# A change to a kernel

A Trainium2 kernel in raw Bass. Each change is traced through the code before it is run; then its result is given, and at the end why.

## The inputs

From the reference program:

~~~python
D_MODEL = 1024
BATCH = 1
SEQ = 256
DEPTH = 1
M_HEADS = 4
M_HEAD_DIM = D_MODEL // (2 * M_HEADS)
M_CHUNK = 64
CONV_W = 4
A_HEADS = 8
A_KV_GROUPS = 2
A_HPG = A_HEADS // A_KV_GROUPS
A_HEAD_DIM = D_MODEL // (2 * A_HEADS)
CMP_BLOCK = 32
CMP_STRIDE = 16
SEL_BLOCK = 64
SEL_TOP_N = 16
WINDOW = 512
Q_BLOCK = 128
FORCED_BONUS = 1e3
NUM_BUCKETS = 32
MAX_DISTANCE = 128
N_EXPERTS = 32
TOP_K = 4
D_EXPERT = D_MODEL
SWIGLU_LIMIT = 7.0
SWIGLU_ALPHA = 1.702
EXPERT_ROWS = 128
EPS = 1e-6
D_MIX = M_HEADS * M_HEAD_DIM + A_HEADS * A_HEAD_DIM
SPLIT_SIZES = (
    M_HEADS * M_HEAD_DIM,
    M_HEADS * M_HEAD_DIM,
    M_HEADS * M_HEAD_DIM,
    M_HEADS * M_HEAD_DIM,
    M_HEADS,
    M_HEADS,
    A_HEADS * A_HEAD_DIM,
    A_KV_GROUPS * A_HEAD_DIM,
    A_KV_GROUPS * A_HEAD_DIM,
    A_KV_GROUPS * A_HEAD_DIM,
    A_KV_GROUPS * A_HEAD_DIM,
    A_KV_GROUPS * A_HEAD_DIM,
    A_KV_GROUPS * A_HEAD_DIM,
    A_HEADS * 3,
)
D_IN = sum(SPLIT_SIZES)
IDX_DIM = 64
def setup_inputs(seed=0):
    out = dict(first_inputs(seed))
    for name, value in second_inputs(seed + 1).items():
        if name != "x":
            out[name + "_2"] = value
    return out
def setup_inputs(seed=0):
    import zlib
    import numpy as np
    out = dict(_drawn_inputs(seed))
    spreads = {}
    factors = {'g_post_ffn': 4.075,
     'pos_cmp_k': 200.0,
     'b_router': 4.311,
     'b_up': 8.0,
     'b_down': 8.0,
     'ada_b_2': 8.0,
     'q_norm_g_2': 8.0,
     'k_norm_g_2': 8.0,
     'idx_k_ln_g_2': 83.279,
     'idx_k_ln_b_2': 200.0,
     'conv_b_2': 8.0,
     'd_skip_2': 5.772,
     'ssm_norm_g_2': 3.676,
     'a_log_2': 29.384}
    for name, (base, spread) in spreads.items():
        noise = np.random.default_rng([zlib.crc32(name.encode()), seed]).standard_normal(out[name].shape)
        drawn = base * np.exp(spread * noise) if base else spread * noise
        out[name] = jnp.asarray(drawn.astype(out[name].dtype))
    for name, factor in factors.items():
        out[name] = (out[name] * factor).astype(out[name].dtype)
    return out
~~~

## The kernel

This version passes the check below. Parts that the changes do not touch are left out, as marked.

~~~python
import itertools
import math
from contextlib import ExitStack, nullcontext
import numpy as np
import concourse.bass as bass
from concourse import mybir
F32 = mybir.dt.float32
F32R = mybir.dt.float32r
BF16 = mybir.dt.bfloat16
I32 = mybir.dt.int32
ALU = mybir.AluOpType
ACT = mybir.ActivationFunctionType
AX = mybir.AxisListType
P = 128
SEQ = 256
TT = SEQ // P
D = 1024
# ... lines 18 to 21 left out
AH, AD = 8, 64
CMP_BLOCK, CMP_STRIDE = 32, 16
NCMP = (SEQ - CMP_BLOCK) // CMP_STRIDE + 1
NBUCKET, MAXDIST = 32, 128
NE, TOPK = 32, 4
# ... lines 27 to 33 left out
SH, SP, SG, SN = 32, 64, 4, 128
# ... lines 35 to 45 left out
C_ID, C_ONES, C_TRI, C_TRIS, C_ZERO, C_CM, C_CMT, C_IOTA = (i * P for i in range(8))
# ... lines 47 to 53 left out
C_W = C_SUM4 + 32
# ... lines 55 to 69 left out
    for at, rot in ((C_FREQ, ROT), (C_FREQ + ROT // 2, IROT)):
# ... lines 71 to 91 left out
    for name, (at, n) in rows.items():
# ... lines 93 to 140 left out
class Steps:
# ... lines 142 to 145 left out
    def link(self, eng, ins):
        self.n += 1
        ins.then_inc(self.order, 1)
        eng.wait_ge(self.order, self.n)
    def done(self, eng, ins, sem):
        n = self.counts.get(sem.name, 0) + 1
        self.counts[sem.name] = n
        ins.then_inc(sem, 1)
        eng.wait_ge(sem, n)
def two_layers(nc, A, cst_in, c32_in, out):
    with ExitStack() as ctx:
        sems = {}
        def sb(name, shape, dt=F32, at=ctx):
            return at.enter_context(nc.sbuf_tensor(name, shape, dt))
        def sm(name):
            if name not in sems:
                sems[name] = nc.alloc_semaphore(name)
            return sems[name]
# ... lines 164 to 166 left out
        ps = ctx.enter_context(nc.psum_tensor("ps", [P, 8, 512], F32))
        cst = sb("cst", [P, C_W])
# ... lines 169 to 172 left out
        rstd = sb("rstd", [P, SEQ])
# ... lines 174 to 179 left out
        idn = cst[:, C_ID:C_ID + P]
        ones = cst[:, C_ONES:C_ONES + P]
# ... lines 182 to 189 left out
        ROWS, TOTAL = 96, SEQ * TOPK
        y_dram = nc.dram_tensor("y_dram", (TOTAL + ROWS, D), F32).ap()
        V = Steps(sm("dve_order"))
# ... lines 193 to 200 left out
        def load_slab(sp, n, spec, stream=""):
# ... lines 202 to 231 left out
        def columns_by_tokens(pe, n, bank, src=None, first=True, last=True):
# ... lines 233 to 239 left out
        def half_slab(pe, n, j2, bank, src, come=None):
# ... lines 241 to 269 left out
        def norm_squares(act, src, sq, tiles, after=None):
# ... lines 271 to 274 left out
        def norm_sums(pe, sq, bank, signal, ready, first, per=1):
# ... lines 276 to 347 left out
        with nc.Block() as block:
            @block.sync
            def _(sp):
                sp.dma_start(xtok, A["x"].rearrange("(t p) d -> p t d", p=P)).then_inc(sm("x_in"), 16)
# ... lines 352 to 354 left out
            def _(pool):
                n = N_OF["in", "kv"]
                pool.wait_ge(sm(f"slab_ready{n % len(slots)}"), slab_count(SLABS1, n))
                pool.dma_start(bgate[:], bass.AP(A["b_gates"].tensor, 0, [[0, P], [1, 8]])).then_inc(sm("small_in"), 16)
                for par in range(2):
                    at = slice(64 * par, 64 * par + 64)
                    every = bass.ds(par, CMP_BLOCK // 2, step=2)
                    for dst, name in ((wck, "w_cmp_k"), (wcv, "w_cmp_v")):
                        pool.dma_start(dst[at, :, :], A[name][every].rearrange("l d e -> d l e")).then_inc(sm("small_in"), 16)
                pool.wait_ge(sm("cst_in"), 16)
                pool.dma_start(y_dram[0:TOTAL, :].rearrange("(p a) d -> p a d", p=P),
                               cst[:, 0:D].unsqueeze(1).to_broadcast([P, TOTAL // P, D])).then_inc(sm("rows_filled"), 16)
                pool.dma_start(wr[:], A["w_router"].rearrange("(k p) e -> p k e", p=P)).then_inc(sm("router_in"), 16)
                pool.dma_start(br[:], A["b_router"]).then_inc(sm("router_in"), 16)
# ... lines 369 to 372 left out
            def _(act):
                act.dma_start(cst[:], cst_in).then_inc(sm("cst_in"), 16)
                for rows, where in ((rows1, R1), (rows2, R2), (rows3, R3)):
                    for vec, (at, n) in where.items():
                        act.dma_start(rows[at:at + n, :], A[vec]).then_inc(sm("rows_in"), 16)
                for kind, name in enumerate(("pos_cmp_k", "pos_cmp_v")):
                    for par in range(2):
                        at = 72 + CMP_BLOCK // 2 * kind
                        act.dma_start(rows2[at:at + CMP_BLOCK // 2, 64 * par:64 * par + 64],
                                      A[name][bass.ds(par, CMP_BLOCK // 2, step=2)]).then_inc(sm("rows_in"), 16)
                act.dma_start(relb[:], A["rel_bias"]).then_inc(sm("c32_in"), 16)
# ... lines 384 to 429 left out
                def exps(u):
                    b, t = UNITS[u]
                    act.wait_ge(sm("logits_ready"), u + 1)
                    L = L1 if t else L0
                    for sl in range(AH):
                        ins = act.activation(L[:, sl, :], L[:, sl, :], ACT.Exp, bias=nmax[:, b, t, sl:sl + 1],
# ... lines 436 to 469 left out
                for h in range(MH):
                    act.activation(LM1[:, h, :], LM1[:, h, :], ACT.Exp, bias=nM[:, 1, h:h + 1])
                    ins = act.activation(LM0[:, h, :], LM0[:, h, :], ACT.Exp, bias=nM[:, 0, h:h + 1])
# ... lines 473 to 507 left out
            def _(pe):
# ... lines 509 to 544 left out
                def turn(u, first, last):
                    for r in range(first, last):
                        dst = ps[:, TURN_BANK[u][r], :]
                        for i in range(4):
# ... lines 549 to 551 left out
                            else:
                                b, t, s, q = ROUNDS[u][r]
                                L = L1 if t else L0
# ... lines 555 to 708 left out
            def _(dve):
                f = gt[:, :, MH:8]
                def logits(u):
# ... lines 712 to 716 left out
                    L = L1 if t else L0
# ... lines 718 to 721 left out
                def probs(u):
                    b, t = UNITS[u]
                    L = L1 if t else L0
# ... lines 725 to 732 left out
                def conv(m, h):
                    dve.wait_ge(sm("in_taken"), 7 + 2 * m + h)
                    for j in (2 * h, 2 * h + 1):
                        dst = qkT[:, 4 * m + j, :]
                        V.link(dve, dve.tensor_scalar(dst, zc[:, j, 0:SEQ], col("conv_qk", 4 * m + j), None, ALU.mult))
                        for tap in range(1, 4):
                            ins = dve.scalar_tensor_tensor(dst, zc[:, j, tap:tap + SEQ], col("conv_qk", 8 * tap + 4 * m + j),
# ... lines 740 to 742 left out
                            else:
                                V.link(dve, ins)
# ... lines 745 to 761 left out
                for k in range(KT):
                    dve.scalar_tensor_tensor(hT[:, k, :], xT[:, k, :], gain[:, k:k + 1], rstd[:], ALU.mult, ALU.mult)\
# ... lines 764 to 767 left out
                for swapped in range(2):
                    if swapped:
                        dve.wait_ge(sm("kvx_in"), 64)
                    for kind in range(2):
                        for par in range(2):
                            half = slice(64 * par, 64 * par + 64)
# ... lines 774 to 789 left out
                for g in range(2):
                    V.link(dve, dve.tensor_copy(kcm[:, g, :], ps[:, 7, g * NCMP:(g + 1) * NCMP]))
                    ins = dve.tensor_copy(vcm[:, g, :], ps[0:NCMP, 7, AD * (g + 1):AD * (g + 2)])
                    (V.done(dve, ins, sm("kcm_ready")) if g else V.link(dve, ins))
# ... lines 794 to 801 left out
                V.link(dve, dve.tensor_tensor(LM1, spread, cst[:, C_ZERO:C_ZERO + SEQ].unsqueeze(1)
                                              .to_broadcast([P, MH, SEQ]), ALU.add))
                V.done(dve, dve.tensor_tensor(LM0, spread[:, :, 0:P], cst[:, C_CM:C_CM + P].unsqueeze(1)
# ... lines 805 to 815 left out
                for par in range(2):
                    heads = slice(4 * par, 4 * par + 4)
# ... lines 818 to 820 left out
                    ins = dve.scalar_tensor_tensor(Lc[:, 1, heads, :], sc[:, 1], AD ** -0.5,
                                                   TB[:, heads, bass.ds(31, NCMP, step=16)], ALU.mult, ALU.add)
                    (V.done(dve, ins, sm("c_copied")) if par else V.link(dve, ins))
# ... lines 824 to 829 left out
                for t in range(TT):
                    ok = cst[:, C_VALC + t * NCMP:C_VALC + (t + 1) * NCMP].unsqueeze(1).to_broadcast([P, AH, NCMP])
# ... lines 832 to 837 left out
                    ins = dve.tensor_tensor(Lc[:, t], Lc[:, t], esum[:, 2, t, :].unsqueeze(2)
                                            .to_broadcast([P, AH, NCMP]), ALU.mult)
                    (V.done(dve, ins, sm("pc_ready")) if t == TT - 1 else V.link(dve, ins))
# ... lines 841 to 868 left out
        PER = -(-SEQ // ROWS)
        UPS, DOWNS = 8, 4
        EXPERT_SEMS = ("b3_in router_in h2_turned h2t_ready routed sel_ready counted count_ready places_summed "
                       "gate_ready gate_turned gt_ready b_part b_rest h2l_ready router_logits router_exp hot_ready "
# ... lines 873 to 879 stand in the diff
        gT = wr[0:NE].rearrange("p k e -> p (k e)")
        moe = ctx.enter_context(ExitStack())
        raw_more = sb("raw_more", [P, 2, 2 * D], at=moe)
        raw = [half for slot in slots for half in (slot[:, 0:4].rearrange("p k n -> p (k n)"), slot[:, 4:8].rearrange("p k n -> p (k n)"))] \
# ... lines 884 to 895 stand in the diff
        def load_down(sp, e, d, sem):
            src = A["w_down"][bass.ds(e, 1), 2 * d * P:2 * (d + 1) * P, :].rearrange("a (f p) n -> p (a f) n", p=P)
            sp.dma_start(raw[UPS + d].rearrange("p (f n) -> p f n", f=2), src).then_inc(sem, 16)
        with ExitStack() as pe_:
            h2h = sb("h2h", [P, TT, D], F32R, at=pe_)
            h2l = sb("h2l", [P, TT, D], F32R, at=pe_)
            hot = sb("hot", [P, TT, TOTAL], F32R, at=pe_)
            row_id = sb("row_id", [P, TOTAL], at=pe_)
            gate = sb("gate", [P, TT, NE], at=pe_)
# ... lines 905 to 908 left out
            sel = sb("sel", [P, TT, NE], at=pe_)
            place = sb("place", [P, TT, NE], at=pe_)
            place4 = sb("place4", [P, TT, 8], at=pe_)
            mine = row_id[:, 0:TT * TOPK * NE].rearrange("p (t j e) -> p t j e", t=TT, j=TOPK)
# ... lines 913 to 919 left out
            last_slab = {n % len(slots): n for n in range(len(SLABS1))}
            two = lambda a, i: a[:, 2 * i:2 * i + 2, :].rearrange("p k t -> p (k t)")
            with nc.Block() as block:
                @block.sync
# ... lines 924 to 930 stand in the diff
                        load_down(sp, 0, d, sm(f"raw_in{UPS + d}"))
                    for n, slot in sorted((n, slot) for slot, n in last_slab.items()):
                        sp.wait_ge(sm("slab_used"), n + 1)
                        for j in (2 * slot, 2 * slot + 1):
# ... lines 935 to 943 left out
                def _(pe):
# ... lines 945 to 968 left out
                    def turn(t):
                        for k in range(KT):
                            mm = pe.transpose(ps[:, 2 * t + k // 4, (k % 4) * P:(k % 4 + 1) * P],
                                              hT[:, k, t * P:(t + 1) * P], idn)
# ... lines 973 to 976 left out
                    for t in range(TT):
                        dst = ps[:, 4, SEQ + t * NE:SEQ + (t + 1) * NE]
                        pe.matmul(dst, parts[:, t * P:(t + 1) * P], cst[:, C_SEL3:C_SEL3 + NE], start=True, stop=False)
                        mm = pe.matmul(dst, cst[0:1, C_ONES:C_ONES + P], br[:], start=False, stop=True)
# ... lines 981 to 984 left out
                    for t in range(TT):
                        mm = pe.matmul(ps[0:NE, 6, SEQ:SEQ + 1], sel[:, t, :], cst[:, C_ONES:C_ONES + 1],
                                       start=(t == 0), stop=(t == TT - 1))
                    mm.then_inc(sm("counted"), 1)
                    tris = cst[:, C_TRIS:C_TRIS + P]
                    here = [ps[:, 5, t * NE:(t + 1) * NE] for t in range(TT)]
                    pe.matmul(here[0], tris, sel[:, 0, :], start=True, stop=False)
                    pe.wait_ge(sm("count_ready"), 1)
                    before = cnt.to_broadcast([NE, P])
                    pe.matmul(here[0], before, cst[0:NE, C_TRIS:C_TRIS + NE], start=False, stop=True)
                    pe.matmul(here[1], tris, sel[:, 1, :], start=True, stop=False)
# ... lines 996 to 1004 stand in the diff
                            ks = range(4 * group, 4 * group + 4)
                            for t in range(TT):
                                pe.wait_ge(sm("h2l_ready"), TT)
                                pe.wait_ge(sm("hot_ready"), 2 * h + t + 1)
# ... lines 1009 to 1019 left out
                    for t in range(TT):
                        mm = pe.transpose(ps[0:NE, 6, t * P:(t + 1) * P], gate[:, t, :], idn)
# ... lines 1022 to 1024 left out
                    pe.matmul(ps[:, 4, 0:24], mrows[:], cst[0:96, C_SUM4:C_SUM4 + 24], start=True, stop=True)\
                        .then_inc(sm("mod_turned"), 1)
                @block.scalar
                def _(act):
                    S.done(act, act.activation(rstd[:, 0:1], cst[:, C_ONES:C_ONES + 1], ACT.Sqrt), sm("root_there"))
# ... lines 1030 to 1061 left out
                    for n in range(2 * KT):
                        act.wait_ge(sm("rows_picked"), n + 1)
                        h, k = divmod(n, KT)
                        if n in (9, 15):
                            at = slice(0, 2 * NE if n == 9 else NE)
# ... lines 1067 to 1069 left out
                               sm("rows_copied"))
                @block.vector
                def _(dve):
                    V.done(dve, dve.tensor_tensor(gain[:], mod[:, 16:24], colv("g_post_mix"), ALU.mult), sm("gain_ready"))
# ... lines 1074 to 1080 stand in the diff
                    norm_rstd(dve, 4, (sm("x_summed"), 2))
                    both = rstd[:].unsqueeze(1).to_broadcast([P, 2, SEQ])
                    for i in range(KT // 2):
                        pair = slice(2 * i, 2 * i + 2)
# ... lines 1085 to 1089 left out
                    for k in range(KT):
                        dve.scalar_tensor_tensor(hT[:, k, :], xT[:, k, :], gain[:, k:k + 1], rstd[:], ALU.mult, ALU.mult)\
# ... lines 1092 to 1096 left out
                    for t in range(TT):
                        V.link(dve, dve.max(top[:, t, :], lg[:, t, 0:NE]))
                        V.link(dve, dve.memset(top[:, t, TOPK:], -2e38))
                        V.link(dve, dve.match_replace(rep[:, t, :], top[:, t, :], lg[:, t, :], -3e38))
                    V.done(dve, dve.tensor_single_scalar(sel[:], rep[:, :, 0:NE], -3e38, ALU.is_equal), sm("sel_ready"))
# ... lines 1102 to 1110 left out
                    V.link(dve, dve.scalar_tensor_tensor(place[:], ps[:, 5, 0:TT * NE].rearrange("p (t e) -> p t e", t=TT), 1.0,
                                                         sel[:], ALU.add, ALU.mult))
                    for t in range(TT):
                        V.link(dve, dve.max(place4[:, t, :], place[:, t, :]))
                    V.link(dve, dve.tensor_scalar(place4[:], place4[:], 1.0, None, ALU.subtract))
                    for h in range(2):
                        at = slice(512 * h, 512 * h + 512)
                        for t in range(TT):
                            V.link(dve, dve.tensor_scalar(hot[:, t, at], row_id[:, at], place4[:, t, 0:1], None, ALU.is_equal))
                            for j in range(1, TOPK):
                                ins = dve.scalar_tensor_tensor(hot[:, t, at], row_id[:, at], place4[:, t, j:j + 1],
                                                               hot[:, t, at].bitcast(F32), ALU.is_equal, ALU.add)
                                (V.done(dve, ins, sm("hot_ready")) if j == TOPK - 1 else V.link(dve, ins))
# ... lines 1124 to 1128 left out
                    V.link(dve, dve.tensor_tensor(rep[:, :, 0:NE], rep[:, :, 0:NE], sel[:], ALU.mult))
                    V.link(dve, dve.tensor_reduce(gsum, rep[:, :, 0:NE], AX.X, ALU.add))
                    V.link(dve, dve.reciprocal(gsum, gsum))
                    V.done(dve, dve.tensor_tensor(gate[:], rep[:, :, 0:NE], gsum.unsqueeze(2)
                                                  .to_broadcast([P, TT, NE]), ALU.mult), sm("gate_ready"))
# ... lines 1134 to 1143 stand in the diff
                        for j in range(TOPK):
                            V.link(dve, dve.scalar_tensor_tensor(mine[:, t, j, :], place[:, t, :], place4[:, t, j:j + 1],
# ... lines 1146 to 1151 stand in the diff
                    dve.wait_ge(sm("mod_turned"), 3)
                    V.link(dve, dve.tensor_tensor(mod2[:], ps[:, 4, 0:24], colv("ada_b_2"), ALU.add))
        xg = sb("xg", [P, KT, ROWS], at=moe)
        one3 = sb("one3", [3 * NE, 32], BF16, at=moe)
        gl = sb("gl", [P, 3, 256], at=moe)
        li = sb("li", [P, 3, 256], at=moe)
        sg = sb("sg", [P, 3, 256], at=moe)
        aT = sb("aT", [P, KT, ROWS], at=moe)
        ye = sb("ye", [P, 3, 256], at=moe)
        got = sb("got", [P, TT, 3, D], at=moe)
# ... lines 1162 to 1167 stand in the diff
        PLACES = (3, 2, 1, 0)
        BUFFER = {3: 0, 2: 1, 1: 2, 0: 0}
        def flagged(eng):
            return eng.If(eng.value_load(flag[0:1, 0:1], min_val=0, max_val=1))
        with nc.Block() as block:
            s = lambda tag, name: sm(tag + name)
            @block.sync
            def _(sp):
# ... lines 1176 to 1189 left out
                with flagged(sp):
                    sp.wait_ge(s("", "down_used"), NE * DOWNS)
                    with sp.Fori(0, NE) as e:
                        for r in range(PER):
                            n = e * PER + r
                            for k in range(UPS):
                                load_up(sp, e, k, s("more_", f"raw_in{k}"))
                            sp.wait_ge(s("more_", "up_used"), n * UPS + UPS)
                            for d in range(DOWNS):
                                load_down(sp, e, d, s("more_", f"raw_in{UPS + d}"))
                    sp.wait_ge(s("more_", "down_used"), NE * PER * DOWNS)
# ... lines 1201 to 1204 left out
            def _(pool):
                def fetch(tag, j):
                    for t in range(TT):
                        pool.indirect_dma_start(got[:, t, BUFFER[j], :], None, y_dram[0:TOTAL, :],
# ... lines 1209 to 1215 stand in the diff
                with flagged(pool):
                    pool.wait_ge(s("", "added"), TT * TOPK)
                    pool.wait_ge(s("more_", "ye_stored"), 32 * NE * PER)
                    for j in PLACES:
                        if j == 0:
                            pool.wait_ge(s("more_", "added"), TT)
                        fetch("more_", j)
            @block.tensor
            def _(pe):
# ... lines 1225 to 1240 left out
                def turn(tag, n):
                    pe.wait_ge(s(tag, "act_ready"), n + 1)
                    for u in range(3):
                        for c in range(2):
                            b = 2 * u + c
                            mm = pe.transpose(ps[:, 3 + b // 4, (b % 4) * P:(b % 4 + 1) * P], gl[:, u, c * P:(c + 1) * P], idn)
                    mm.then_inc(s(tag, "act_turned"), 1)
                def down(tag, n):
                    pe.wait_ge(s(tag, "aT_ready"), n * 2 + 2)
                    pe.wait_ge(s(tag, "ye_copied"), n + 1)
                    for f in range(KT):
                        if f % 2 == 0:
                            pe.wait_ge(s(tag, f"raw_in{UPS + f // 2}"), n * 16 + 16)
                        w = raw[UPS + f // 2][:, (f % 2) * D:(f % 2 + 1) * D]
                        for u in range(3):
                            for q, _, block_of, part in TILES[u]:
                                mm = pe.matmul(ps[32 * q:32 * q + 32, 5 + u, 0:256], aT[:, f, 32 * block_of:32 * block_of + 32],
# ... lines 1258 to 1269 stand in the diff
                    pe.wait_ge(s("", "lin_ready"), i + 1)
# ... lines 1271 to 1288 stand in the diff
                        mm = pe.matmul(sums[:, k, t * P:(t + 1) * P], acc[:, t, k * P:(k + 1) * P], diag[:, t, :],
                                       start=True, stop=True)
                    if k % 2 == 1:
                        mm.then_inc(sm("sum_turned"), 1)
                norm_sums(pe, sq, 0, "x_summed", "sq_ready", KT)
            @block.scalar
            def _(act):
                def start_of(e, r):
                    return act.value_load(first_row[0:1, bass.ds(e + r * (NE + 1), 1)], min_val=0, max_val=TOTAL)
                def rows(tag, e, r):
                    act.activation(one3[:], sel3[:, bass.ds(e, 1)].to_broadcast([3 * NE, 32]), ACT.Copy)\
                        .then_inc(s(tag, "xg_ready"), 1)
                    act.activation(xg[:], xsel[:, :, bass.ds(start_of(e, r), ROWS)], ACT.Copy).then_inc(s(tag, "xg_ready"), 1)
                def sigmoid(tag, n):
                    act.wait_ge(s(tag, "glu_ready"), n + 1)
                    act.activation(sg[:], gl[:], ACT.Sigmoid, scale=ALPHA).then_inc(s(tag, "sig_ready"), 1)
                def turned(tag, n):
                    act.wait_ge(s(tag, "act_turned"), n + 1)
                    flat = bank2(3)[:, 0:6 * P].rearrange("p (b t) -> p b t", b=6)
                    act.activation(aT[:, 0:6, :], flat[:, :, 0:ROWS], ACT.Copy).then_inc(s(tag, "aT_ready"), 1)
                    act.activation(aT[:, 6:8, :].rearrange("p c (u t) -> p u c t", u=3),
                                   flat[:, :, ROWS:].rearrange("p (u c) t -> p u c t", u=3), ACT.Copy)\
                        .then_inc(s(tag, "aT_ready"), 1)
                def store(tag, e, r, n):
                    row = start_of(e, r)
                    act.wait_ge(s(tag, "ye_copied"), n + 2)
                    act.dma_start(y_dram[bass.ds(row, ROWS), 0:768], ye[0:ROWS].rearrange("p u n -> p (u n)"))\
                        .then_inc(s(tag, "ye_stored"), 16)
                    act.dma_start(y_dram[bass.ds(row, ROWS), 768:D].rearrange("(u p) n -> p u n", u=3), ye[ROWS:P])\
                        .then_inc(s(tag, "ye_stored"), 16)
                rows("", 0, 0)
                sigmoid("", 0)
                rows("", 1, 0)
                with act.Fori(0, NE - 1) as i:
                    turned("", i)
                    sigmoid("", i + 1)
# ... lines 1325 to 1331 stand in the diff
                        for r in range(PER):
                            n = e * PER + r
                            sigmoid("more_", n)
                            turned("more_", n)
                            rows("more_", e + (r + 1) // PER, (r + 1) % PER)
# ... lines 1337 to 1343 stand in the diff
                S.done(act, act.activation(ssq[:], ssq[:], ACT.Sqrt), sm("ssq_root"))
                norm_squares(act, xT, sq, range(KT), ("x2_ready", 0))
                norm_root(act, 4)
                for k in range(KT):
# ... lines 1348 to 1351 left out
            def _(dve):
                def swiglu(tag, n):
                    dve.wait_ge(s(tag, "up_used"), n * UPS + UPS)
                    dve.tensor_scalar(gl[:], ps[:, 0:3, 0:256], LIMIT, None, ALU.min).then_inc(s(tag, "glu_ready"), 1)
                    dve.tensor_scalar(li[:], ps[:, 0:3, 256:512], LIMIT, -LIMIT, ALU.min, ALU.max).then_inc(s(tag, "lin_ready"), 1)
                    dve.wait_ge(s(tag, "glu_ready"), n + 1)
                    dve.wait_ge(s(tag, "lin_ready"), n + 1)
                    dve.scalar_tensor_tensor(li[:], li[:], 1.0, gl[:], ALU.add, ALU.mult).then_inc(s(tag, "act_linked"), 1)
                    dve.wait_ge(s(tag, "act_linked"), n + 1)
                    dve.wait_ge(s(tag, "sig_ready"), n + 1)
                    dve.tensor_tensor(gl[:], li[:], sg[:], ALU.mult).then_inc(s(tag, "act_ready"), 1)
                def copy_y(tag, n):
                    dve.wait_ge(s(tag, "down_used"), n * DOWNS + DOWNS)
                    dve.tensor_copy(ye[:], ps[:, 5:8, 0:256]).then_inc(s(tag, "ye_copied"), 1)
# ... lines 1366 to 1384 stand in the diff
                copy_y("", 0)
                with dve.Fori(1, NE - 1) as i:
                    swiglu("", i + 1)
                    dve.wait_ge(s("", "ye_stored"), i * 32)
# ... lines 1389 to 1401 stand in the diff
                            n = e * PER + r
                            swiglu("more_", n)
                            copy_y("more_", n)
                            dve.wait_ge(s("more_", "ye_stored"), n * 32 + 32)
                            dve.memset(li[:], 0.0).then_inc(s("more_", "ye_emptied"), 1)
                            dve.wait_ge(s("more_", "ye_emptied"), n + 1)
                    add("more_", 3)
                    add("more_", 2)
                    add("more_", 1)
                    add_bias("more_")
                    add("more_", 0)
                V.link(dve, dve.tensor_tensor(gain[:], mod[:, 40:48], colv("g_post_ffn"), ALU.mult))
                dve.wait_ge(sm("ssq_ready"), TT)
                V.done(dve, dve.tensor_scalar(ssq[:], ssq[:], 1.0 / D, EPS, ALU.mult, ALU.add), sm("ssq_mean"))
                dve.wait_ge(sm("ssq_root"), 1)
                V.link(dve, dve.reciprocal(ssq[:], ssq[:]))
                for t in range(TT):
                    V.done(dve, dve.tensor_scalar(diag[:, t, :], idn, ssq[:, t:t + 1], None, ALU.mult), sm("diag_ready"))
# ... lines 1420 to 1425 left out
                for k in range(KT):
                    dve.scalar_tensor_tensor(hT[:, k, :], xT[:, k, :], gain[:, k:k + 1], rstd[:], ALU.mult, ALU.mult)\
                        .then_inc(sm("h_scaled"), 1)
        moe.close()
        retire(" ".join(n for n in list(sems) if n in EXPERT_SEMS or n.startswith("more_")))
# ... lines 1431 to 1471 left out
        def unit_by_columns(pe, u, bank, src, srcs, groups=(range(KT),), come=None):
# ... lines 1473 to 1491 left out
        pos = sb("pos", [P, TT], I32, at=att2)
        posf = sb("posf", [P, TT], at=att2)
        if True:
            with nc.Block() as block:
# ... lines 1496 to 1500 left out
                def _(act):
                    for name, (at, w) in BC.items():
                        act.dma_start(bc[:, at:at + w], bass.AP(A[name].tensor, 0, [[0, P], [1, w]]))\
                            .then_inc(sm("bc_in"), 16)
                    with nc.allow_non_contiguous_dma("256 positions"):
                        act.dma_start(pos[:], A["positions_2"].rearrange("(t p) a -> p (t a)", p=P)).then_inc(sm("pos_in"), 16)
# ... lines 1507 to 1515 left out
                def _(pe):
                    for u in range(U_ZA):
                        n, c = divmod(u, 2)
# ... lines 1519 to 1550 left out
        with ExitStack() as pi:
# ... lines 1552 to 1588 left out
            with nc.Block() as block:
# ... lines 1590 to 1594 left out
                def _(pool):
                    G.done(pool, pool.memset(taps[:], 0.0), sm("taps_zero"))
                    for i in range(HALVES - ZHALVES):
                        pool.wait_ge(sm("half_taken"), ZHALVES + i + 1)
                        c = xbc[:, 2 * i:2 * i + 2, :]
                        for tap in range(3):
                            ins = pool.tensor_tensor(c, c, taps[:, i % 2, tap], ALU.add)
# ... lines 1602 to 1606 left out
                def _(act):
                    taken = [0]
                    def silu(i):
                        act.wait_ge(sm("b_conv_ready"), i + 1)
                        for j in range(2):
                            k = 2 * i + j
                            ins = act.activation(xbc[:, k, :], xbc[:, k, :], ACT.Silu, bias=col("conv_b_2", k))
                        S.done(act, ins, sm("b_silu_ready"))
                    def take(count):
                        for _ in range(count):
# ... lines 1617 to 1623 left out
                            else:
# ... lines 1625 to 1629 left out
                                for j in range(2):
                                    for tap in range(4):
                                        late = 3 - tap
                                        dst = taps[:, i % 2, tap, j, late:] if late else xbc[:, 2 * i + j, :]
                                        ins = act.activation(dst, src[:, j, 0:SEQ - late], ACT.Copy,
# ... lines 1635 to 1655 left out
                    def exps(t):
                        act.wait_ge(sm("b_logits"), t + 1)
                        L = A1 if t else A0
                        for h in range(QH):
                            ins = act.activation(L[:, h, :], L[:, h, :], ACT.Exp, bias=nm2[:, t, h:h + 1],
# ... lines 1661 to 1679 left out
                def _(pe):
# ... lines 1681 to 1702 left out
                    def turn(t, s_):
                        L = A1 if t else A0
# ... lines 1705 to 1750 left out
                def _(dve):
# ... lines 1752 to 1792 left out
                    for t in range(TT):
# ... lines 1794 to 1796 left out
                        for h in range(IH):
                            src = ps[:, 6 + h % 2, (h // 2) * w:(h // 2) * w + w]
                            dst = s_ if h == 0 else tmp[:, 0:w]
                            ins = dve.tensor_scalar(dst, src, 0.0, wix[:, t, h:h + 1], ALU.max, ALU.mult)
# ... lines 1801 to 1815 left out
                        L = A1 if t else A0
# ... lines 1817 to 1821 left out
                    for t in range(TT):
                        L = A1 if t else A0
# ... lines 1824 to 1840 left out
        with ExitStack() as pj:
# ... lines 1842 to 1866 left out
            with nc.Block() as block:
# ... lines 1868 to 1989 left out
                def _(dve):
# ... lines 1991 to 2012 left out
                    for t in range(TT):
                        yv = y[:, t, :].rearrange("p (h q) -> p h q", h=SH)
                        ins = dve.tensor_tensor(yv, xs[:, t, :].rearrange("p (h q) -> p h q", h=SH),
# ... lines 2016 to 2081 left out
        with ExitStack() as pk:
# ... lines 2083 to 2086 left out
            with nc.Block() as block:
# ... lines 2088 to 2131 left out
                def _(act):
                    for i in range(8):
                        act.wait_ge(sm("y_turned"), i + 1)
                        for j in range(2):
                            kk = 2 * i + j
                            ins = act.activation(yh[:, kk, :], ps[:, i % 4, j * SEQ:(j + 1) * SEQ], ACT.Copy,
# ... lines 2138 to 2215 left out
~~~

## The check

Each version is built for the chip and then run in the instruction-level simulator with its race detector on. The run must end, and the outputs must be finite and agree with the reference within bounds. A version can fail by a data race, a semaphore race, a deadlock, NaN or inf, wrong values, a read of memory that it has not written, or a refusal by the build. The simulator fills memory that was never written with NaN and refuses most reads of bytes that still belong to an earlier tile.

## Change 1, to the kernel above

~~~diff
--- before.py
+++ after.py
@@ -873,7 +873,7 @@
                        "rows_picked rows_copied root_there ysq_ready ysum_ready y_scaled gain_ready x1sq_ready x1_ready "
                        "parts_made parts_copied totals_summed "
                        "xg_ready up_used down_used glu_ready lin_ready act_linked sig_ready act_ready act_turned aT_ready "
-                       "ye_emptied ye_copied ye_stored bdn_in added bias_summed bias_added "
+                       "hot31_ready hot31_turned bias_started ye_emptied ye_copied ye_stored bdn_in added bias_summed bias_added "
                        "ssq_ready ssq_mean ssq_root diag_ready sum_turned").split() \
             + [f"raw_in{j}" for j in range(UPS + DOWNS)] \
             + [f"got{j}{t}" for j in range(TOPK) for t in range(TT)]
@@ -884,12 +884,14 @@
             + [raw_more[:, j, :] for j in range(2)]
         dest = sb("dest", [P, TT, TOPK], I32, at=moe)
         gate4 = sb("gate4", [P, TT, TOPK], at=moe)
-        bdn = sb("bdn", [NE, D], at=moe)
+        low_high = sb("low_high", [P, D], at=moe)
+        bdn = low_high[0:NE, :]
+        last_row, last_gate, gate0 = [rstd[:, TT * i:TT * i + TT] for i in range(3)]
         xsel = sb("xsel", [P, KT, TOTAL + ROWS], at=moe)
         bup = sb("bup", [3 * NE, 2 * DE], BF16, at=moe)
         sel3 = sb("sel3", [3 * NE, NE + 1], BF16, at=moe)
         flag = sb("flag", [1, 1], I32, at=moe)
-        first_row = sb("first_row", [1, PER * (NE + 1)], I32, at=moe)
+        first_row = rstd[0:1, 32:32 + PER * (NE + 1)].bitcast(I32)
         def load_up(sp, e, k, sem):
             src = A["w_up"][bass.ds(e, 1), k * P:(k + 1) * P, :].rearrange("a p n -> p (a n)")
             sp.dma_start(raw[k], src).then_inc(sem, 16)
@@ -924,7 +926,7 @@
                 def _(sp):
                     for n in range(N_OF["in", "o"] + 1 + SLOTS, len(SLABS1)):
                         load_slab(sp, n, SLABS1[n])
-                    sp.dma_start(bdn[:], A["b_down"]).then_inc(sm("bdn_in"), 16)
+                    sp.dma_start(bdn, A["b_down"]).then_inc(sm("bdn_in"), 16)
                     for part in range(3):
                         sp.dma_start(b3[NE * part:NE * part + NE, :], A["b_up"]).then_inc(sm("b3_in"), 16)
                     for d in (2, 3):
@@ -996,9 +998,8 @@
                     pe.matmul(here[1], ones, sel[:, 0, :], start=False, stop=False)
                     pe.matmul(here[1], before, cst[0:NE, C_TRIS:C_TRIS + NE], start=False, stop=True)\
                         .then_inc(sm("places_summed"), 1)
-                    pe.matmul(ps[0:1, 7, 0:NE], cst[:, C_ONES:C_ONES + 1], sel[:, 0, :], start=True, stop=False)
-                    pe.matmul(ps[0:1, 7, 0:NE], cst[:, C_ONES:C_ONES + 1], sel[:, 1, :], start=False, stop=True)\
-                        .then_inc(sm("totals_summed"), 1)
+                    pe.matmul(ps[:, 7, 0:NE], ones, sel[:, 0, :], start=True, stop=False)
+                    pe.matmul(ps[:, 7, 0:NE], ones, sel[:, 1, :], start=False, stop=True).then_inc(sm("totals_summed"), 1)
                     mod(17, 4)
                     for h in range(2):
                         for group in range(2):
@@ -1074,7 +1075,6 @@
                     V.link(dve, dve.memset(sel3[:, NE:], 0.0))
                     V.link(dve, dve.tensor_copy(sel3[:, 0:NE], cst[0:3 * NE, C_SEL3:C_SEL3 + NE]))
                     V.link(dve, dve.memset(lg[:, :, NE:], -2e38))
-                    V.link(dve, dve.memset(first_row[:], 0))
                     for i in range(TOTAL // P):
                         V.link(dve, dve.tensor_scalar(row_id[:, i * P:(i + 1) * P], cst[:, C_IOTA:C_IOTA + P], float(i * P),
                                                       None, ALU.add))
@@ -1134,10 +1134,14 @@
                     dve.wait_ge(sm("totals_summed"), 1)
                     V.link(dve, dve.tensor_reduce(fl, ps[0:1, 7, 0:NE], AX.X, ALU.max))
                     V.link(dve, dve.tensor_single_scalar(flag[:], fl, float(ROWS), ALU.is_gt))
+                    V.link(dve, dve.memset(first_row, 0))
                     for r in range(PER):
                         V.link(dve, dve.tensor_scalar(first_row[:, r * (NE + 1):r * (NE + 1) + NE], ps[0:1, 5, 0:NE],
                                                       float(r * ROWS), float(TOTAL), ALU.add, ALU.min))
                     V.link(dve, dve.memset(xsel[:, :, TOTAL:], 0.0))
+                    V.link(dve, dve.tensor_scalar(last_row, place[:, :, NE - 1], ps[:, 7, NE - 1:NE], float(-TOTAL - 1),
+                                                  ALU.add, ALU.add))
+                    V.link(dve, dve.tensor_copy(last_gate, gate[:, :, NE - 1]))
                     V.link(dve, dve.tensor_copy(dest[:], place4[:, :, 0:TOPK]))
                     V.link(dve, dve.tensor_scalar(place4[:], place4[:], 1.0, None, ALU.add))
                     for t in range(TT):
@@ -1146,6 +1150,7 @@
                                                                  gate[:, t, :], ALU.is_equal, ALU.mult))
                     V.link(dve, dve.tensor_reduce(gate4[:].rearrange("p t j -> p (t j)"),
                                                   mine.rearrange("p t j e -> p (t j) e"), AX.X, ALU.add))
+                    V.link(dve, dve.scalar_tensor_tensor(gate0, last_row, 0.0, gate4[:, :, 0], ALU.is_lt, ALU.mult))
                     rest(2, NE)
                     dve.wait_ge(sm("gate_turned"), 1)
                     V.link(dve, dve.tensor_copy(gT[:], ps[0:NE, 6, 0:SEQ]))
@@ -1162,6 +1167,8 @@
         ssq = sb("ssq", [P, TT], at=moe)
         acc = hT[:].rearrange("p k t -> p (k t)").rearrange("p (t d) -> p t d", t=TT)
         diag = gl[:, 0, :].rearrange("p (t n) -> p t n", t=TT)
+        picks = sb("picks", [ROWS, TT * P], at=moe)
+        picks3 = low_high[ROWS:P, 0:3 * TT * P].rearrange("p (u n) -> p u n", u=3)
         sq = xsel[:].rearrange("p k r -> p (k r)")[:, 0:KT * SEQ].rearrange("p (k t) -> p k t", k=KT)
         sums = ps[:, 4:8, :].rearrange("p b (h t) -> p (b h) t", h=2)
         TILES = [[(q, u, q, u) for q in range(3)] + [(3, u, u, 3)] for u in range(3)]
@@ -1209,7 +1216,7 @@
                                                 bass.IndirectOffsetOnAxis(dest[:, t, j:j + 1], 0))\
                             .then_inc(s(tag, f"got{j}{t}"), 16)
                 for j in PLACES:
-                    pool.wait_ge(s("", "ye_stored"), 32 * (NE - j))
+                    pool.wait_ge(s("", "ye_stored"), 32 * (NE - max(j, 1)))
                     if j == 0:
                         pool.wait_ge(s("", "added"), TT)
                     fetch("", j)
@@ -1258,12 +1265,30 @@
                                                w[:, 256 * part:256 * part + 256], start=(f == 0), stop=(f == KT - 1))
                         if f % 2 == 1:
                             mm.then_inc(s(tag, "down_used"), 1)
-                def down_bias(tag):
-                    for t in range(TT):
-                        for h in range(2):
-                            mm = pe.matmul(ps[:, 2 * t + h, :], gT[:, t * P:(t + 1) * P], bdn[:, 512 * h:512 * h + 512],
-                                           start=True, stop=True)
-                    mm.then_inc(s(tag, "bias_summed"), 1)
+                def down_bias(banks, last):
+                    for b in banks:
+                        t, h = divmod(b, 2)
+                        mm = pe.matmul(ps[:, b, :], gT[:, t * P:(t + 1) * P], bdn[:, 512 * h:512 * h + 512],
+                                       start=True, stop=last, skip_group_check=not last)
+                    return mm
+                def last_rows():
+                    for t in range(TT):
+                        at = slice(t * P, (t + 1) * P)
+                        pe.matmul(ps[:, 2 * t, :], picks[:, at], ye[0:ROWS, 0:2, :].rearrange("p u n -> p (u n)"),
+                                  start=False, stop=True, skip_group_check=True)
+                        pe.matmul(ps[:, 2 * t + 1, 0:256], picks[:, at], ye[0:ROWS, 2, :], start=False, stop=True,
+                                  skip_group_check=True)
+                        for u in range(3):
+                            mm = pe.matmul(ps[:, 2 * t + 1, 256:512], picks3[:, u, at], ye[ROWS:P, u, :], start=False,
+                                           stop=(u == 2), skip_group_check=True)
+                        mm.then_inc(s("", "bias_summed"), 1)
+                pe.wait_ge(sm("hot31_ready"), TT)
+                for t in range(TT):
+                    at = slice(256 + t * P, 256 + (t + 1) * P)
+                    pe.matmul(ps[0:ROWS, 5, at], li[:, t, 0:ROWS], idn, start=True, stop=True)
+                    for u in range(3):
+                        mm = pe.matmul(ps[ROWS:P, 5 + u, at], li[:, t, 32 * u:32 * u + 32], idn, start=True, stop=True)
+                mm.then_inc(sm("hot31_turned"), 1)
                 up("", 0)
                 with pe.Fori(0, NE - 1) as i:
                     pe.wait_ge(s("", "glu_ready"), i + 1)
@@ -1271,18 +1296,22 @@
                     up("", i + 1, lambda: turn("", i))
                     down("", i)
                 turn("", NE - 1)
+                pe.wait_ge(sm("bdn_in"), 16)
+                down_bias(range(3), False)
                 down("", NE - 1)
-                pe.wait_ge(sm("bdn_in"), 16)
-                down_bias("")
+                down_bias(range(3, 4), False).then_inc(s("", "bias_started"), 1)
+                pe.wait_ge(s("", "bias_started"), 1)
+                pe.wait_ge(s("", "ye_copied"), NE + 1)
+                last_rows()
                 with flagged(pe):
-                    pe.wait_ge(s("", "added"), TT * TOPK)
+                    pe.wait_ge(s("", "bias_added"), TT)
                     with pe.Fori(0, NE) as e:
                         for r in range(PER):
                             n = e * PER + r
                             up("more_", n)
                             turn("more_", n)
                             down("more_", n)
-                    down_bias("more_")
+                    down_bias(range(4), True).then_inc(s("more_", "bias_summed"), 1)
                 pe.wait_ge(sm("diag_ready"), TT)
                 for k in range(KT):
                     for t in range(TT):
@@ -1325,7 +1354,7 @@
                     rows("", i + 2, 0)
                     store("", i, 0, i)
                 turned("", NE - 1)
-                store("", NE - 1, 0, NE - 1)
+                act.activation(sg[:, 0, 0:1], cst[:, C_ONES:C_ONES + 1], ACT.Sqrt).then_inc(s("", "sig_ready"), 1)
                 with flagged(act):
                     rows("more_", 0, 0)
                     with act.Fori(0, NE) as e:
@@ -1337,7 +1366,7 @@
                             store("more_", e, r, n)
                     act.wait_ge(s("more_", "added"), TT * TOPK)
                 for t in range(TT):
-                    act.wait_ge(s("", "added"), TT * (TOPK - 1) + t + 1)
+                    act.wait_ge(s("", "bias_added"), t + 1)
                     S.done(act, act.activation(sq[:, 4 * t:4 * t + 4, :].rearrange("p k t -> p (k t)"), acc[:, t, :], ACT.Square,
                                                accum_out=ssq[:, t:t + 1]), sm("ssq_ready"))
                 act.wait_ge(sm("ssq_mean"), 1)
@@ -1366,19 +1395,26 @@
                 def add(tag, j):
                     for t in range(TT):
                         dve.wait_ge(s(tag, f"got{j}{t}"), 16)
+                        weight = gate0[:, t:t + 1] if j == 0 and not tag else gate4[:, t, j:j + 1]
                         if j == PLACES[0]:
-                            ins = dve.tensor_scalar(acc[:, t, :], got[:, t, BUFFER[j], :], gate4[:, t, j:j + 1], None, ALU.mult)
+                            ins = dve.tensor_scalar(acc[:, t, :], got[:, t, BUFFER[j], :], weight, None, ALU.mult)
                         else:
                             dve.wait_ge(s(tag, "added"), TT * PLACES.index(j) - TT + t + 1)
-                            ins = dve.scalar_tensor_tensor(acc[:, t, :], got[:, t, BUFFER[j], :], gate4[:, t, j:j + 1],
+                            ins = dve.scalar_tensor_tensor(acc[:, t, :], got[:, t, BUFFER[j], :], weight,
                                                            acc[:, t, :], ALU.mult, ALU.add)
                         ins.then_inc(s(tag, "added"), 1)
                 def add_bias(tag):
-                    dve.wait_ge(s(tag, "bias_summed"), 1)
-                    for t in range(TT):
-                        dve.wait_ge(s(tag, "added"), TT * (TOPK - 1) - TT + t + 1)
+                    for t in range(TT):
+                        dve.wait_ge(s(tag, "bias_summed"), 1 if tag else t + 1)
+                        dve.wait_ge(s(tag, "added"), TT * (TOPK - 1 if tag else TOPK) - TT + t + 1)
                         dve.tensor_tensor(acc[:, t, :], acc[:, t, :], bank2(2 * t), ALU.add).then_inc(s(tag, "bias_added"), 1)
                         dve.wait_ge(s(tag, "bias_added"), t + 1)
+                for t in range(TT):
+                    V.done(dve, dve.tensor_scalar(li[:, t, 0:ROWS], cst[:, C_IOTA:C_IOTA + ROWS], last_row[:, t:t + 1],
+                                                  last_gate[:, t:t + 1], ALU.is_equal, ALU.mult), sm("hot31_ready"))
+                dve.wait_ge(sm("hot31_turned"), 1)
+                V.link(dve, dve.tensor_copy(picks[:], ps[0:ROWS, 5, 256:512]))
+                V.link(dve, dve.tensor_copy(picks3, ps[ROWS:P, 5:8, 256:512]))
                 dve.memset(ye[:], 0.0).then_inc(s("", "ye_copied"), 1)
                 swiglu("", 0)
                 swiglu("", 1)
@@ -1389,13 +1425,12 @@
                     copy_y("", i)
                 add("", 3)
                 add("", 2)
+                add("", 1)
                 dve.wait_ge(s("", "ye_stored"), (NE - 1) * 32)
                 copy_y("", NE - 1)
-                add("", 1)
+                add("", 0)
                 add_bias("")
-                add("", 0)
                 with flagged(dve):
-                    dve.wait_ge(s("", "ye_stored"), NE * 32)
                     dve.memset(ye[:], 0.0).then_inc(s("more_", "ye_copied"), 1)
                     with dve.Fori(0, NE) as e:
                         for r in range(PER):
~~~

### Trace

1. Hunks in order.
- `EXPERT_SEMS` gains `hot31_ready`, `hot31_turned`, `bias_started`.
- `bdn` becomes partitions 0:32 of the new `low_high` [128,1024]; `last_row`, `last_gate`, `gate0` are `rstd` columns 0:2, 2:4, 4:6; `first_row` moves to `rstd[0:1, 32:131]` as I32.
- The `bdn` load keeps its semaphore.
- The totals matmul fills all 128 partitions of bank 7, columns 0:32.
- The `first_row` memset moves below the `totals_summed` wait; DVE writes `last_row`, `last_gate`, `gate0`.
- New `picks` [96,256]; `picks3` is `low_high[96:128, 0:768]`.
- Pool fetch waits use `max(j, 1)`.
- PE: new `down_bias`, `last_rows`, a prologue into banks 5 to 7; the tail is reordered.
- ACT: expert 31's store goes, a Sqrt into `sg[:, 0, 0:1]` comes; the squares wait on `bias_added`.
- DVE: `gate0` weight, new `add_bias` waits, a prologue, reordered tail, the flagged `ye_stored` wait removed.

2. Values. For a token with expert 31 selected, `place` holds row+1, and expert 31's first row is 1024−cnt. So `last_row` = row+1+cnt−1025 = local row, at least 0. Unselected: cnt−1025, negative, never equal to the iota. `place4` is sorted descending and expert 31 owns the highest rows, so it sits at j=0; `gate0` zeroes that weight exactly when `last_row` is at least 0. Fetch j=0 of such a row reads either the `rows_filled` constants or expert 30's overhang: finite if `cst[:, 0:D]` is finite, times zero. The arithmetic holds.

3. Aliases in `rstd`. Does a write overtake the last use as a norm scale? The `hT` scaling that reads `rstd[:]` comes earlier on DVE with `V.link` steps between. ACT's `root_there` write and the later `norm_root` are not fully printed; the final `norm_root(act, 4)` follows the expert loop on ACT, after the last `value_load` of `first_row`. Byte offset 128 is element aligned. Columns 0:6 and 32:131 are disjoint.

4. The pointer scalar `ps[:, 7, NE-1:NE]` lies in PSUM beside an SBUF tensor input; the PSUM page of the Trainium skill limits tensor inputs from PSUM to one and excludes pointer scalars. It is read after `totals_summed`. Lines 1009 to 1019 are left out, so which banks the row-picking matmuls take is not shown.

5. Prologue. DVE writes `li[:, t, 0:96]`, `hot31_ready` reaches 2, PE waits for 2. PE writes bank 5 partitions 0:96 and banks 5 to 7 partitions 96:128, columns 256:512, each with `start=True, stop=True`; clearing bits leaves data. DVE waits `hot31_turned` and copies all those bytes, every one written. `swiglu("", 0)` rewrites `li` after that wait. `down("", 0)` waits `ye_copied` at 1, given by the memset after both linked copies, so banks 5 to 7 are free again.

6. Store counts. ACT's loop stores i = 0..30, 32 each: 992. Pool waits 32·29=928, 960, 992, 992, all reachable. Fetch j=0 into buffer 0 waits `added` at 2. DVE order: `add` 3, 2, 1 give `added` 6; `ye_stored` 992; `copy_y(31)`; `add 0` waits `added` 5 and 6 and brings 8. `add_bias` waits 4·2−2+t+1 = 7, 8, and `bias_summed` 1, 2. `ye_copied` ends at 1+32 = 33, the value PE waits for. No cycle: `copy_y(31)` needs `down_used` 128, which depends on `aT_ready` 64 and `ye_copied` 32 only.

7. `down_bias(range(3), False)` writes banks 0 to 2 after `turn(31)` waited `act_ready` 32, so `swiglu(31)` has finished reading them. Bank 3 is written after `down(31)` waited `aT_ready` 64, so ACT's read of `bank2(3)` is complete. `last_rows` accumulates with `start=False` onto banks whose bits one full-bank `start=True` matmul set; `down` clears only banks 5 to 7.

8. Row tiles. `down_bias` uses rows 0:32, `picks` rows 0:96, `picks3` with `ye[ROWS:P]` rows 96:128; both operands start at the same partition. The PSUM page warns that different row tiles must not write one bank at once. `bias_started` separates the bias from `last_rows`. Inside `last_rows`, bank 2t+1 takes columns 0:256 from rows 0:96 and, directly after with no wait, columns 256:512 from rows 96:128. The page's measured collision is for row tiles of one tiling mode; a 96-row and a 32-row matmul differ in tile size, and the Trainium skill does not say whether these overlap. A possible bank conflict.

9. The new Sqrt on ACT writes `sg[:, 0, 0:1]`. Earlier readers: DVE's `swiglu(31)` multiply, which raises `act_ready` to 32; `turn(31)` follows, and `turned("", 31)` waits `act_turned` 32 before the Sqrt. The earlier writer `sigmoid(31)` lies before that chain through `sig_ready`. `sig_ready` goes to 33; the last wait on it, for 32, was passed before that increment by the same chain. Does a later write of `sg` follow unordered? Nothing waits for 33.

10. Is the branch taken? `flag` needs a count above 96; the mean is 1024/32 = 32. `b_router` is scaled by 4.311, but its base spread is not printed. The skew may be there to reach the branch; that cannot be settled from the printed lines.

11. Removed flagged wait. `dve.memset(ye[:], 0.0)` must follow PE's reads of `ye` and store 30: `add_bias` waited `bias_summed` 2, carried by the last matmul, and matmuls complete in program order by the TensorE page; `ye_stored` 992 was waited. PE's flagged `up` waits `bias_added` 2, after DVE's reads of banks 0 to 3. The `more_` stores into `y_dram` follow `got0t`, which `add 0` waited on. Flagged `add("more_", 3)` overwrites `acc` and uses `gate4`, so the redo is whole. In that path `add 0` follows `add_bias`, which ends on a wait.

12. `more_xg` rows: ACT rewrites `xg` and `one3` after `act_turned` 32, which follows `up(31)`. Space grows by 1 KiB for `picks`, since `bdn` already reserved 4 KiB on every partition, less `first_row`; the total cannot be formed.

13. Weighing. Counts, values and the tail all close. A possible fault, not certain, is the row-tile pair in bank 2t+1, at disjoint columns across differing tile sizes. The riskiest new access on the main path is `last_rows` reading `ye` and accumulating on the bias, closed by `pe.wait_ge(s("", "ye_copied"), NE + 1)` and the `bias_started` wait. The forecast is a pass, with a data race as the likeliest failure.

Verdict before the run: it passes the check (chance of passing: 62 in 100).

### Result

The version passed the check.

## Why change 1 passed

A near version failed with a data race:

~~~text
PsumBankConflict: PSUM bank conflict (core 0): PE WRITE(ps) and the earlier PE WRITE(ps) both use PSUM bank 3, partitions 0-31, and nothing orders them: the earlier instruction is PE instruction #7540 and engine PE is only synchronized with PE instructions through #7539. PSUM collision: two Tensor Engine matmuls from different row tiles (stationary operands at SBUF partitions 0 and 96, tiling mode 32x128) write the same PSUM bank quadrant (partitions 0-127 and 0-127) without ordering. The PE array runs different row tiles of one tiling mode concurrently; on trn2 this is NRT error 1004 (PSUM_COLLISION) at 4 or more fp32 columns per matmul and silently wrong sums at 1-2 columns.
[cut]
~~~

From that version to this one:

~~~diff
--- before.py
+++ after.py
@@ -874,5 +874,5 @@
                        "parts_made parts_copied totals_summed "
                        "xg_ready up_used down_used glu_ready lin_ready act_linked sig_ready act_ready act_turned aT_ready "
-                       "hot31_ready hot31_turned ye_emptied ye_copied ye_stored bdn_in added bias_summed bias_added "
+                       "hot31_ready hot31_turned bias_started ye_emptied ye_copied ye_stored bdn_in added bias_summed bias_added "
                        "ssq_ready ssq_mean ssq_root diag_ready sum_turned").split() \
             + [f"raw_in{j}" for j in range(UPS + DOWNS)] \
@@ -1300,5 +1300,6 @@
                 down_bias(range(3), False)
                 down("", NE - 1)
-                down_bias(range(3, 4), False)
+                down_bias(range(3, 4), False).then_inc(s("", "bias_started"), 1)
+                pe.wait_ge(s("", "bias_started"), 1)
                 pe.wait_ge(s("", "ye_copied"), NE + 1)
                 last_rows()
~~~

The tightest spot is bank 3 in PE's tail. `down_bias(range(3, 4), False)` writes it with `gT` as stationary operand, 32 rows from partition 0. `last_rows` then adds into `ps[:, 2 * t + 1, 256:512]` with `picks3`, 32 rows from partition 96; for t = 1 that is bank 3 again.

The rule comes from the Trainium skill's page "PSUM — Partial Sum Buffer", and the message repeats it: two matmuls from different row tiles of one tiling mode may not write one bank quadrant without ordering.

The near version issued the bank 3 bias matmul with no increment. It failed on bank 3 with "stationary operands at SBUF partitions 0 and 96, tiling mode 32x128". Those are the `gT` and `picks3` shapes, and the bias matmul is the only printed matmul of that shape into bank 3, so it is the earlier write, #7540. Its only wait, `ye_copied` at `NE + 1` = 33, follows `down_used` 128 and so covers PE only through the last matmul of `down("", NE - 1)`. That covers the bias in banks 0 to 2, issued earlier, but not bank 3.

`.then_inc(s("", "bias_started"), 1)` with `pe.wait_ge(s("", "bias_started"), 1)` closes the gap. The 96-row `picks` matmul beside `picks3` in banks 1 and 3 raised nothing in the simulator; on a chip, not run.

The trace in hindsight. One word of step 6 is false: `down_used` 128 does not depend on `aT_ready` 64 and `ye_copied` 32 "only", since `down` also waits on its `raw_in` semaphores and `pe.wait_ge(sm("bdn_in"), 16)` now stands before it; the run ended, so no cycle arose. Step 8 decided it: it named the row-tile rule and `bias_started` as the line separating the bias from `last_rows`, the very line the near version lacks. The counts recompute: stores 992, pool waits 928, 960, 992, 992, `added` 8, `ye_copied` 33.

The pass settles step 8's doubt about the 96-row and 32-row pair for the simulator only. Whether the flagged branch ran is not shown, so step 10 stays open. Steps 2, 3, 4, 10 and 12 rested on left-out lines.

To carry over. When a change makes matmuls of one tiling mode, with stationary operands at different start partitions, write one PSUM bank quadrant, check that between them a semaphore incremented by the earlier matmul, or by a later one, is waited on, or that an explicit drain stands there. A wait that reaches PE through another engine covers only matmuls up to the one that fed that chain.
